# A change to a kernel

A Trainium2 kernel in Tile for eight cores. Each change is traced through the code before it is run; then its result is given, and at the end why.

## The inputs

From the reference program:

~~~python
D_MODEL = 1024
BATCH = 1
SEQ = 256
DEPTH = 1
GRID_W = 64
CTX_LEN = 256
RET_HEADS = 8
RET_QK_DIM = 128
RET_V_DIM = 256
RET_QK = RET_HEADS * RET_QK_DIM
RET_V = RET_HEADS * RET_V_DIM
RET_CHUNK = 128
ROPE_BASE = 10000.0
CONV_DIM = D_MODEL
CONV_WIDTH = 31
N_BRANCHES = 2
N_GROUPS = 4
EXPERTS_PER_GROUP = 8
N_EXPERTS = N_GROUPS * EXPERTS_PER_GROUP
EXPERT_TOP_K = 2
EXPERT_FF = 512
LN_EPS = 1e-5
ALPHA = (2.0 * DEPTH) ** 0.25
BETA = (8.0 * DEPTH) ** -0.25
Q_OFF = 0
K_OFF = Q_OFF + RET_QK
V_OFF = K_OFF + RET_QK
G_OFF = V_OFF + RET_V
GLU_OFF = G_OFF + RET_V
GATE_OFF = GLU_OFF + 2 * CONV_DIM
IN_COLS = GATE_OFF + N_BRANCHES * D_MODEL
kernel_name = 'hybrid_retention_conformer_hmoe_block'
~~~

The reference program's inputs, by name, type and shape, before any split over the cores:

~~~text
x: bfloat16 [1, 256, 1024]
c: bfloat16 [1, 1024]
ctx: bfloat16 [1, 256, 1024]
c_ctx: bfloat16 [1024]
w_ada: bfloat16 [1, 1024, 6144]
b_ada: bfloat16 [1, 6144]
w_in: bfloat16 [1, 1024, 10240]
b_in: bfloat16 [1, 10240]
ret_decay_fwd: bfloat16 [1, 8]
ret_decay_bwd: bfloat16 [1, 8]
w_ret_out: bfloat16 [1, 2048, 1024]
conv_dw: bfloat16 [1, 31, 1024]
conv_dw_b: bfloat16 [1, 1024]
conv_ln_g: bfloat16 [1, 1024]
conv_ln_b: bfloat16 [1, 1024]
w_conv_out: bfloat16 [1, 1024, 1024]
b_conv_out: bfloat16 [1, 1024]
w_mix_out: bfloat16 [1, 1024, 1024]
b_mix_out: bfloat16 [1, 1024]
ln1_g: bfloat16 [1, 1024]
ln1_b: bfloat16 [1, 1024]
w_router_grp: bfloat16 [1, 1024, 4]
b_router_grp: bfloat16 [1, 4]
w_router_exp: bfloat16 [1, 1024, 32]
b_router_exp: bfloat16 [1, 32]
w_exp_gate: bfloat16 [1, 32, 1024, 512]
w_exp_up: bfloat16 [1, 32, 1024, 512]
w_exp_down: bfloat16 [1, 32, 512, 1024]
ln2_g: bfloat16 [1, 1024]
ln2_b: bfloat16 [1, 1024]
~~~

## The kernel

This version passes the check below. Parts that the changes do not touch are left out, as marked.

~~~python
import math
import numpy as np
import ml_dtypes
import concourse.bass as bass
from concourse import mybir
BF = mybir.dt.bfloat16
F32 = mybir.dt.float32
I32 = mybir.dt.int32
AF = mybir.ActivationFunctionType
OP = mybir.AluOpType
AX = mybir.AxisListType
GROUPS = [list(range(8))]
ALPHA = 2.0 ** 0.25
EPS = 1e-5
CAP = 64
XC = 32
GATE = (1, 3, 3, 2)
CHUNKS = ((0, 512), (512, 256), (768, 256))
CORES = ("core_a", "core_b", "hbm")
def input_shard_spec():
    return {
        "w_exp_gate": (None, CORES, None, None),
# ... lines 23 to 34 left out
    }
def _rope_tables():
    t = np.arange(256)
    r = (t // 64).astype(np.float32)
    col = (t % 64).astype(np.float32)
    inv = (10000.0 ** (-np.arange(32, dtype=np.float32) / 32)).astype(np.float32)
    ang = np.concatenate([r[:, None] * inv, col[:, None] * inv], axis=-1)
    ang = np.concatenate([ang, ang], axis=-1)
    cs = np.stack([np.cos(ang).T, np.sin(ang).T], axis=1)
    return np.ascontiguousarray(cs.astype(ml_dtypes.bfloat16))
def kernel(tc, ins, outs):
    nc = tc.nc
    V, S, T, G, SP = nc.vector, nc.scalar, nc.tensor, nc.gpsimd, nc.sync
# ... lines 48 to 50 left out
    with (
        tc.tile_pool(name="sb", bufs=1) as sb,
        tc.tile_pool(name="ps", bufs=1, space=bass.MemoryType.PSUM) as psp,
    ):
        shared = {"xg": "w_ret", "zdg": "dt1", "qr1_": "gab0",
                  "msend": "ysend_b", "mxs": "ysend_a", "hsb": "sg",
                  "vt_": "s_l", "xb": "qk", "m1": "vl", "m2": "vc", "g2s": "s_c", "b2s": "qkr", "ln1_r": "ret", "ln1_sq": "ret_t",
# ... lines 58 to 60 left out
        def st(shape, dt, name):
            return sb.tile(shape, dt, name=name, tag=shared.get(name, name))
        turn = [0, 7]
        def ps(shape=None, dt=F32, name="acc"):
            tag = f"acc{turn[0] % turn[1]}"
            turn[0] += 1
            return psp.tile(shape or [128, 512], dt, name=name, tag=tag, bufs=1)
        bulk = []
        gate = [None]
        def big(out_, in_, depth=3):
            d = SP.dma_start(out=out_, in_=in_)
            if len(bulk) >= depth:
                tc.add_manual_dep(d.ins, bulk[-depth].ins.name, sync_dep, reason="limit queued bytes")
            if gate[0] is not None:
                tc.add_manual_dep(d.ins, gate[0].ins.name, sync_dep, reason="queue behind an exchange")
                gate[0] = None
            bulk.append(d)
            return d
# ... lines 79 to 87 left out
        fin = [st([128, 2, 512], BF, f"fin{n}") for n in range(2)]
        with (
            tc.collective(
                replica_groups=GROUPS,
# ... lines 92 to 95 left out
        ):
            def xchg(k, dst, pieces, **kw):
                inc = 0
                for d, s in pieces:
                    inc += cc.remote_dma_broadcast_einops(d, s, remote_sem=cc.sems[k], **kw)
                cc.wait_inc(cc.sems[k], inc, acquire=[dst])
# ... lines 102 to 136 left out
            iof = st([128, 256], F32, "iof")
            G.iota(iof[:], pattern=[[1, 256]], base=0, channel_multiplier=0, allow_small_or_imprecise_dtypes=True)
            pf = st([128, 1], F32, "pf")
            G.iota(pf[:], pattern=[[0, 1]], base=0, channel_multiplier=1, allow_small_or_imprecise_dtypes=True)
            ipi = st([128, 1], I32, "ipi")
            G.iota(ipi[:], pattern=[[0, 1]], base=0, channel_multiplier=1)
            diff = st([128, 2, 256], F32, "diff")
            G.iota(diff[:], pattern=[[-128, 2], [1, 256]], base=0, channel_multiplier=-1, allow_small_or_imprecise_dtypes=True)
            fm32 = st([128, 128], F32, "fm32")
            G.iota(fm32[:], pattern=[[0, 4], [1, 32]], base=0, channel_multiplier=0, allow_small_or_imprecise_dtypes=True)
            fd32 = st([128, 128], F32, "fd32")
            G.iota(fd32[:], pattern=[[1, 4], [0, 32]], base=0, channel_multiplier=0, allow_small_or_imprecise_dtypes=True)
            nhalf = st([128, 4], F32, "nhalf")
            G.memset(nhalf[:], -0.5)
# ... lines 151 to 164 left out
            G.memset(top[0:1, :], 1.0)
            warm = st([128, 512], BF, "warm")
            V.memset(warm[:], 0.0)
            ones_b = st([128, 256], BF, "ones_b")
            V.memset(ones_b[:], 1.0)
            ones_f = st([128, 128], F32, "ones_f")
            V.memset(ones_f[:], 1.0)
# ... lines 172 to 177 left out
            V.tensor_scalar(id_f[:], iof[:, 0:128], pf[:], None, op0=OP.is_equal)
            pmi = st([128, 2], I32, "pmi")
            V.tensor_scalar(pmi[:, 0:1], ipi[:], 15, None, op0=OP.bitwise_and)
            V.tensor_scalar(pmi[:, 1:2], ipi[:], 31, None, op0=OP.bitwise_and)
# ... lines 182 to 197 left out
            V.tensor_scalar(f16[:, 1, :], iof[:, 0:32], cols[:, 2:3], None, op0=OP.is_equal)
            def heat(n):
                p_w = ps()
                for _ in range(n):
                    T.matmul(p_w[:], warm[:, 0:128], warm[:], start=True, stop=True)
            heat(5)
            x_t = st([128, 8, 256], BF, "x_t")
            c_t = st([128, 8, 256], BF, "c_t")
            def tr_in(src, p_ts, tt):
                for k in range(8):
                    r_ = T.transpose(p_ts[k // 4][:, k % 4, 128 * tt:128 * tt + 128], src[:, tt, 128 * k:128 * k + 128], id_b[:])
                return r_
            p_xt = [ps([128, 4, 256], BF, "tr") for _ in range(2)]
            tr_in(x_sb, p_xt, 0)
            heat(2)
            p_a = ps()
            for k in range(8):
# ... lines 215 to 266 left out
            smalls += [(w_rt[:, 0:32].rearrange("p (j c) -> p j c", j=4), ins["w_router_grp"][0].rearrange("(j p n) c -> p j (n c)", j=4, n=2)),
                       (w_rt[:, 32:288].rearrange("p (j c) -> p j c", j=4), ins["w_router_exp"][0].rearrange("(j p n) c -> p j (n c)", j=4, n=2)),
                       (b_rt[:, 0:4], ins["b_router_grp"][:, :]), (b_rt[:, 4:36], ins["b_router_exp"][:, :])]
            def small(n):
                for o_, i_ in smalls[:n]:
                    SP.dma_start(out=o_, in_=i_)
                del smalls[:n]
            small(2)
            w_eg, w_eu, w_ed = {}, {}, {}
            homes = {(1, 0, 0): "x_sb", (1, 0, 1): "w_a", (1, 1, 0): "x_t", (1, 1, 1): "w_z2",
                     (2, 0, 0): "c_sb", (2, 0, 1): "we_x", (2, 1, 0): "we_y", (2, 1, 1): "c_t",
                     (3, 0, 0): "w_qk", (3, 0, 1): "w_v", (3, 1, 0): "uc_t", (3, 1, 1): "w_g"}
            early = ("w_gt", "u_t", "w_b0", "w_b1")
            todo = [(e, gu, kk) for e in range(4) for gu in range(2) for kk in range(2)] + \
                   [(0, e) for e in range(4)] + [(n, e) for n in (1, 2) for e in range(4)]
            def load(count):
                for key in todo[:count]:
                    if len(key) == 3:
                        e, gu, kk = key
                        dd, nm = (w_eg, "w_exp_gate") if gu == 0 else (w_eu, "w_exp_up")
                        t_ = f"we{e}{gu}{kk}"
                        dd[e, kk] = sb.tile([128, 4, 512], BF, name=t_, tag=homes.get(key, t_))
                        big(dd[e, kk][:], ins[nm][0, e].rearrange("(k p) c -> p k c", p=128)[:, 4 * kk:4 * kk + 4, :])
                    else:
# ... lines 291 to 293 left out
                        w_ed[key] = sb.tile([128, 4, wd], BF, name=t_, tag=early[e] if n == 0 else shared[t_])
                        big(w_ed[key][:], ins["w_exp_down"][0, e].rearrange("(k p) c -> p k c", p=128)[:, :, lo:lo + wd], 3 if n == 0 else 5)
                    small(2)
                del todo[:count]
            load(4)
            heat(3)
            p_m = ps()
            for m in range(2):
# ... lines 302 to 304 left out
            p_m4 = p_m[:, 0:32].rearrange("p (m r l) -> p m r l", m=2, l=2)
            def bias4(t_, lo):
                return t_[:, lo:lo + 8].rearrange("p (r m) -> p m r", m=2).unsqueeze(3).to_broadcast([128, 2, 4, 2])
            V.tensor_tensor(mt4[:, :, 4:8, :], p_m4[:, :, 4:8, :], bias4(bsc, 8), op=OP.add)
            V.tensor_tensor(mt4[:, :, 0:4, :], p_m4[:, :, 0:4, :], bias4(brt, 0), op=OP.add)
            u_t = st([128, 8, 256], BF, "u_t")
            uc_t = st([128, 8, 256], BF, "uc_t")
            def modul(dst, src, k, c, act):
                r = 2 * (k // 2) + c
                sc, sh = mt[:, k % 2, 8 + r:9 + r], mt[:, k % 2, r:r + 1]
                if act:
                    S.activation(dst[:, k, :], src[:, k, :], AF.Identity, scale=sc, bias=sh)
                else:
                    V.tensor_scalar(dst[:, k, :], src[:, k, :], sc, sh, op0=OP.mult, op1=OP.add)
            for k in range(8):
                modul(u_t, x_t, k, 0, k in (2, 5, 7))
            prow = st([128, 3], I32, "prow")
            V.tensor_scalar(prow[:, 2:3], ipi[:], 4, 1, op0=OP.logical_shift_right, op1=OP.logical_shift_left)
            V.tensor_scalar(prow[:, 1:2], ipi[:], 1, None, op0=OP.bitwise_and)
# ... lines 324 to 329 left out
            V.tensor_scalar(id32[:], iof[:, 0:32], pm[:, 1:2], None, op0=OP.is_equal)
            def proj_t(dst, w, act):
                for k in range(8):
                    T.matmul(dst, w[:, k, :], act[:, k, :], start=(k == 0), stop=(k == 7))
            def proj(dst, w, b, act, tt):
                for k in range(8):
                    T.matmul(dst, act[:, k, 128 * tt:128 * tt + 128], w[:, k, :], start=(k == 0), stop=False)
                T.matmul(dst, top[:], brow[:, b, :], start=False, stop=True)
            p_zb = ps()
            proj_t(p_zb[:, 0:256], w_zb, u_t)
            p_cr = ps([128, 64], BF, "tr")
            T.transpose(p_cr[:, 0:32], crow[:], id_b[0:32, 0:32])
            p_d = ps()
            T.matmul(p_d[:, 0:2], ones_b[0:1, 0:128], dec[0:1, :], start=True, stop=True)
            w_tap = st([128, 32], BF, "w_tap")
            V.tensor_copy(w_tap[:], p_cr[:, 0:32])
# ... lines 346 to 352 left out
            for cb in range(4):
                for a in range(4):
                    T.matmul(p_ws[32 * a:32 * a + 32, 8 * cb:8 * cb + 8], id_b[:, 32 * cb:32 * cb + 32],
                             w_tap[:].rearrange("p (t a) -> p t a", a=4)[:, :, a], start=True, stop=True, tile_position=(0, 32 * a))
            V.tensor_scalar(zsig[:], zsig[:], 0.5, 0.5, op0=OP.mult, op1=OP.add)
            w_st = st([128, 32], BF, "w_st")
# ... lines 359 to 373 left out
            for cb in range(4):
                p_zs = ps()
                for a in range(4):
                    T.matmul(p_zs[32 * a:32 * a + 32, 0:284], id_b[:, 32 * cb:32 * cb + 32], zp[:, a:a + 284], start=True, stop=True,
                             tile_position=(0, 32 * a))
                if cb % 2 == 0:
                    V.tensor_copy(z_st[cb][:], p_zs[:, 0:284])
                else:
                    S.copy(z_st[cb][:], p_zs[:, 0:284])
            p_k = ps()
# ... lines 384 to 394 left out
            dt1 = st([128, 2, 256], F32, "dt1")
            V.tensor_scalar(dt1[:], diff[:], 0.0, lg[:, 0:1], op0=OP.max, op1=OP.mult)
            V.tensor_scalar(dmat[:], diff[:], 0.0, lg[:, 3:4], op0=OP.min, op1=OP.mult)
            V.tensor_tensor(dmat[:], dmat[:], dt1[:], op=OP.add)
# ... lines 399 to 407 left out
            p_rot = ps()
            T.matmul(p_rot[:], rot_m[:], qk[:].rearrange("p a t -> p (a t)"), start=True, stop=True)
            p_cb = ps([128, 64], BF, "tr")
            T.transpose(p_cb[:, 0:4], crw[:], id_b[0:4, 0:4])
# ... lines 412 to 422 left out
            for n, z_ in enumerate((zc, zq)):
                for tt in range(2):
                    T.matmul(p_st[:, 2 * n + tt:2 * n + tt + 1], z_[:, 128 * tt:128 * tt + 128], ones_b[:, 0:1], start=True, stop=True)
            p_zt = ps([128, 2, 128], BF, "tr")
            for tt in range(2):
# ... lines 428 to 458 left out
            for jt in range(2):
                T.matmul(p_s[:, 256 * jt:256 * jt + 256], qkr[:, 1, 128 * jt:128 * jt + 128], qkr[:, 0, :], start=True, stop=True)
            s_l = st([128, 2, 256], BF, "s_l")
            V.tensor_tensor(s_l[:], p_s[:].rearrange("p (a t) -> p a t", a=2), dmat[:], op=OP.mult)
# ... lines 463 to 466 left out
            for jt in range(2):
                T.matmul(p_s2[:, 256 * jt:256 * jt + 256], kc[:, 128 * jt:128 * jt + 128], qkr[:, 0, :], start=True, stop=True)
            rs4 = st([128, 4], F32, "rs4")
            V.tensor_reduce(rs4[:], r_s[:].rearrange("p r f -> p f r"), axis=AX.X, op=OP.add)
            V.tensor_scalar(rs4[:], rs4[:], 1.0 / 1024.0, None, op0=OP.mult)
            zm2 = st([128, 2], F32, "zm2")
# ... lines 473 to 489 left out
            for it in range(2):
                po = p_o[:, 256 * it:256 * it + 256]
                for jt in range(2):
                    T.matmul(po, s_l[:, jt, 128 * it:128 * it + 128], vl[:, jt, :], start=(jt == 0), stop=False)
                for jt in range(2):
                    T.matmul(po, s_c[:, jt, 128 * it:128 * it + 128], vc[:, jt, :], start=False, stop=(jt == 1))
            sel_f = st([128, 4, 128], BF, "sel_f")
            for q in range(4):
# ... lines 498 to 520 left out
            ysend_b = st([128, 8, 2, 128], BF, "ysend_b")
            def y_out(dst, it, hf, lhs, w_, scale):
                p_y = ps()
                for n, l_ in enumerate(lhs):
                    T.matmul(p_y[:], l_, w_[n], start=(n == 0), stop=(n == len(lhs) - 1))
                o_ap, p_yv = dst[:, 4 * hf:4 * hf + 4, it, :], p_y[:].rearrange("p (s c) -> p s c", s=4)
                if hf == 0:
                    return V.tensor_copy(o_ap, p_yv) if scale is None else V.tensor_scalar(o_ap, p_yv, scale, None, op0=OP.mult)
                return S.copy(o_ap, p_yv) if scale is None else S.activation(o_ap, p_yv, AF.Copy, scale=scale)
            for it in range(2):
                for hf in range(2):
# ... lines 532 to 536 left out
            for k2 in range(2):
                for j in range(4):
                    k = 2 * j + k2
                    T.matmul(p_b[32 * j:32 * j + 32, :], scv[:, 0:1, k].to_broadcast([128, 32]), w_b[k // 4][:, k % 4, :],
                             start=(k2 == 0), stop=(k2 == 1 and j > 0), tile_position=(0, 32 * j))
            T.matmul(p_b[0:32, :], top[:, 0:32], bada[:], start=False, stop=True, tile_position=(0, 0))
            p_rt = ps([128, 2, 2, 128], BF, "tr")
            for it in range(2):
# ... lines 545 to 556 left out
            V.tensor_copy(m_b[:, 0, :], p_b[:])
            V.tensor_tensor(m_b[:, 1, :], p_b[:], m_b[:, 0, :], op=OP.subtract)
            xchg(4, r_b[:], [(r_b[:], m_b[0:128:32].rearrange("p l (m f) -> p (l m) f", m=2))], repeat="R p q f -> S (R p q) f")
            load(GATE[1])
            proj_t(p_gt[:, 256:512], w_gt[:, 1], u_t)
            for n in range(2):
                S.activation(gab[:, n, :], p_gt[:, 256 * n:256 * n + 256], AF.Tanh, scale=0.5, bias=bh[:, 2 + n:3 + n])
            V.tensor_scalar(gab[:], gab[:], 0.5, 0.5, op0=OP.mult, op1=OP.add)
            m1 = st([128, 256], F32, "m1")
            m2 = st([128, 256], F32, "m2")
            mgt = st([128, 256], BF, "mgt")
            mxs = st([128, 2, 1024], BF, "mxs")
            p_ys = {}
            def col_sum(r_t, h):
                p_ys[h] = ps()
                for rr in range(8):
                    T.matmul(p_ys[h][:, 0:128], r_t[:, rr, 128 * h:128 * h + 128], id_b[:], start=(rr == 0), stop=(rr == 7))
            vb = st([128, 5, 256], F32, "vb")
            for n in range(5):
                p_q = ps()
                T.matmul(p_q[:, 0:256], sel_b[:], vrow[:, n, :], start=True, stop=True)
                S.copy(vb[:, n, :], p_q[:, 0:256])
            p_x = ps()
            for j in range(4):
                T.matmul(p_x[32 * j:32 * j + 32, 0:256], id_b[0:32, 0:32], x32[:, 256 * j:256 * j + 256], start=True, stop=True,
                         tile_position=(0, 32 * j))
            xb = st([128, 256], F32, "xb")
            S.activation(xb[:], p_x[:, 0:256], AF.Copy, scale=ALPHA)
            w_rf = st([128, 8, 36], F32, "w_rf")
            V.tensor_copy(w_rf[:, :, 0:4], w_rt[:, 0:32].rearrange("p (k c) -> p k c", k=8))
            V.tensor_copy(w_rf[:, :, 4:36], w_rt[:, 32:288].rearrange("p (k c) -> p k c", k=8))
            b_rf = st([1, 36], F32, "b_rf")
            V.tensor_copy(b_rf[:], b_rt[:])
            heat(4)
            for h in range(2):
                col_sum(r_yb, h)
                V.scalar_tensor_tensor(m2[:, 128 * h:128 * h + 128], p_ys[h][:, 0:128], ccol[:, 3:4], gab[:, 1, 128 * h:128 * h + 128],
                                       op0=OP.add, op1=OP.mult)
            for h in range(2):
                col_sum(r_ya, h)
                hs = slice(128 * h, 128 * h + 128)
                V.tensor_tensor(m1[:, hs], gab[:, 0, hs], p_ys[h][:, 0:128], op=OP.mult)
                V.tensor_tensor(mgt[:, hs], m1[:, hs], m2[:, hs], op=OP.add)
            for h in range(2):
                for hf in range(2):
                    p_e = ps()
                    T.matmul(p_e[:], mgt[:, 128 * h:128 * h + 128], w_mx[:, 512 * hf:512 * hf + 512], start=True, stop=True)
                    if hf == 0:
                        V.tensor_copy(mxs[:, h, 512 * hf:512 * hf + 512], p_e[:])
                    else:
                        gate[0] = S.copy(mxs[:, h, 512 * hf:512 * hf + 512], p_e[:])
                xchg((2, 13)[h], r_mx[h][:], [(r_mx[h][:], mxs[:, h, :])], rearrange="R (S p) f -> S (R p) f")
            load(GATE[2])
            mb = st([128, 4, 256], F32, "mb")
            for q in range(3):
                p_q = ps()
                T.matmul(p_q[:, 0:256], sel_f[:, q, :], r_b[:], start=True, stop=True)
                if q == 2:
                    S.add(mb[:, q, :], p_q[:, 0:256], 1.0)
                else:
                    S.copy(mb[:, q, :], p_q[:, 0:256])
            gtm, shf, scf = (mb[:, q, :] for q in range(3))
            bmx, g1, b1, g2, b2 = (vb[:, n, :] for n in range(5))
            vt_ = st([128, 256], F32, "vt_")
            V.tensor_tensor(vt_[:], gtm, bmx, op=OP.mult)
            V.tensor_tensor(xb[:], xb[:], vt_[:], op=OP.add)
            g2s = st([128, 256], F32, "g2s")
            b2s = st([128, 256], F32, "b2s")
            V.tensor_tensor(g2s[:], g1, scf, op=OP.mult)
            V.tensor_tensor(b2s[:], b1, scf, op=OP.mult)
            V.tensor_tensor(b2s[:], b2s[:], shf, op=OP.add)
            heat(6)
            p_mx = ps()
            for h in range(2):
                for j in range(4):
                    T.matmul(p_mx[32 * j:32 * j + 32, 0:256], f16[:, h, :], r_mx[h][:, 256 * j:256 * j + 256],
                             start=(h == 0), stop=(h == 1), tile_position=(0, 32 * j))
            S.activation(expw[:], eps_r[:], AF.Exp)
            def col_norm(r, stt, eps, gain, bias, name):
                sq = st([128, 256], F32, name + "_sq")
                S.activation(sq[:], r, AF.Square, accum_out=stt[:, 1:2])
                V.tensor_scalar(stt[:, 2:3], stt[:, 0:1], -1.0, None, op0=OP.mult)
                p_n = ps()
                T.matmul(p_n[:, 0:3], ones_f[0:1, :], eps, start=True, stop=False)
                T.matmul(p_n[:, 0:3], gsum[:], stt[:, 0:3], start=False, stop=True)
                mv = st([128, 4], F32, name + "_mv")
                V.tensor_copy(mv[:, 0:3], p_n[:, 0:3])
                mv_i = V.scalar_tensor_tensor(mv[:, 3:4], mv[:, 0:1], mv[:, 2:3], mv[:, 1:2], op0=OP.mult, op1=OP.add)
                G.tensor_tensor(mv[:, 3:4], mv[:, 3:4], nhalf[:, 0:1], op=OP.pow)
                t_ = st([128, 256], F32, name + "_t")
                V.scalar_tensor_tensor(t_[:], r, mv[:, 0:1], gain, op0=OP.subtract, op1=OP.mult)
                return t_, mv, mv_i
            uf = st([128, 256], F32, "uf")
            uh = st([128, 256], BF, "uh")
            n1 = st([128, 256], F32, "ln1_r")
            stt1 = st([128, 3], F32, "ln1_st")
            V.tensor_tensor(n1[:], p_mx[:, 0:256], gtm, op=OP.mult)
            V.scalar_tensor_tensor(n1[:], n1[:], 1.0, xb[:], op0=OP.mult, op1=OP.add, accum_out=stt1[:, 0:1])
            t1, mv1, _ = col_norm(n1[:], stt1, eps_r[0:1, 0:3], g2s[:], b2s[:], "ln1")
            p_gf = [ps() for _ in range(2)]
            for j in range(4):
                T.matmul(p_gf[j // 2][:, 256 * (j % 2):256 * (j % 2) + 256], e3[:, j:j + 1].to_broadcast([128, 128]), r_b[:], start=True, stop=True)
            gtfb = st([128, 1024], BF, "gtfb")
            for hf in range(2):
                S.activation(gtfb[:, 512 * hf:512 * hf + 512], p_gf[hf][:], AF.Copy, scale=1.0 / ALPHA)
            V.scalar_tensor_tensor(uf[:], t1[:], mv1[:, 3:4], b2s[:], op0=OP.mult, op1=OP.add)
            gate[0] = V.scalar_tensor_tensor(uh[:], t1[:], mv1[:, 3:4], b2s[:], op0=OP.mult, op1=OP.add)
            xchg(5, u_all[:], [(u_all[:, :, 256 * j:256 * j + 256], uh[32 * j:32 * j + 32, :]) for j in range(4)], repeat="R (h p) f -> S (R p) h f", sizes={"h": 2})
            load(GATE[3])
            p_t = ps()
            for hf in range(2):
                T.transpose(p_t[:, 128 * hf:128 * hf + 128], uf[:].rearrange("p (c n) -> p n c", n=2)[:, hf], id_f[:])
            ut2 = st([128, 2, 128], F32, "ut2")
            V.tensor_copy(ut2[:, 0, :], p_t[:, 0:128])
            S.copy(ut2[:, 1, :], p_t[:, 128:256])
            p_l = ps()
            T.matmul(p_l[0:32, 0:36], ones_f[0:1, 0:32], b_rf[:], start=True, stop=False)
            for n in range(2):
                for j in range(4):
                    T.matmul(p_l[0:32, 0:36], ut2[:, n, 32 * j:32 * j + 32], w_rf[:, 2 * j + n, :], start=False, stop=(n == 1 and j == 3))
            p_es = [psp.tile([128, 512], F32, name=f"p_es{n}", tag=f"acc{3 + n}", bufs=1) for n in range(4)]
            for n in range(9):
                T.matmul(p_es[n % 4][:], warm[:, 0:128], warm[:], start=True, stop=n < 5)
            turn[:] = [0, 3]
            rc = st([32, 16], F32, "rc")
            V.tensor_reduce(rc[:, 0:1], p_l[0:32, 0:4], axis=AX.X, op=OP.max)
            pen = st([32, 4], F32, "pen")
            V.tensor_scalar(pen[:], p_l[0:32, 0:4], rc[:, 0:1], -1e30, op0=OP.is_lt, op1=OP.mult)
            V.tensor_scalar(rc[:, 8:9], rc[:, 0:1], -1.0, None, op0=OP.mult)
            gsm = st([32, 4], F32, "gsm")
            S.activation(gsm[:], p_l[0:32, 0:4], AF.Exp, bias=rc[:, 8:9], accum_out=rc[:, 3:4])
            elm = st([32, 4, 8], F32, "elm")
            elf = elm[:].rearrange("p g e -> p (g e)")
            V.tensor_tensor(elm[:], p_l[0:32, 4:36].rearrange("p (g e) -> p g e", g=4), pen[:].unsqueeze(2).to_broadcast([32, 4, 8]), op=OP.add)
            m8 = st([32, 8], F32, "m8")
            V.max(m8[:], elf)
            V.tensor_tensor(rc[:, 1:2], m8[:, 0:1], m8[:, 1:2], op=OP.subtract)
            S.activation(rc[:, 2:3], rc[:, 1:2], AF.Tanh, scale=0.5)
            S.activation(expw[:], eps_r[:], AF.Silu)
            V.reciprocal(rc[:, 4:5], rc[:, 3:4])
            V.tensor_scalar(rc[:, 5:6], rc[:, 4:5], 0.5, None, op0=OP.mult)
            cmb = st([32, 4, 32], F32, "cmb")
            for n in range(2):
                V.tensor_scalar(cmb[:, n, :], elf, m8[:, n:n + 1], rc[:, 5:6], op0=OP.is_equal, op1=OP.mult)
            V.tensor_tensor(cmb[:, 2, :], cmb[:, 0, :], cmb[:, 1, :], op=OP.subtract)
            V.tensor_tensor(cmb[:, 3, :], cmb[:, 0, :], cmb[:, 1, :], op=OP.add)
            gate[0] = V.scalar_tensor_tensor(cmb[:, 0, :], cmb[:, 2, :], rc[:, 2:3], cmb[:, 3, :], op0=OP.mult, op1=OP.add)
            xchg(6, w_my[:], [(w_my[:], cmb[:, 0, :])], rearrange="R (h p) (S e) -> S (R p) h e", sizes={"h": 2})
            load(99)
            msk = st([128, 2, 4], BF, "msk")
            V.tensor_scalar(msk[:], w_my[:], 0.0, None, op0=OP.is_gt)
            p_c = ps()
            mskf = msk[:].rearrange("p h e -> p (h e)")
            T.matmul(p_c[:, 0:8], tri[:], mskf, start=True, stop=False)
            T.matmul(p_c[:, 4:8], ones_b[:, 0:128], msk[:, 0, :], start=False, stop=True)
            T.matmul(p_c[0:1, 16:20], ones_b[:, 0:1], msk[:, 0, :], start=True, stop=False)
            T.matmul(p_c[0:1, 16:20], ones_b[:, 0:1], msk[:, 1, :], start=False, stop=True)
            heat(6)
            pos = st([128, 8], F32, "pos")
            V.tensor_scalar(pos[:], mskf, -1e6, 1e6, op0=OP.mult, op1=OP.add)
            V.tensor_tensor(pos[:], pos[:], p_c[:, 0:8], op=OP.add)
            P1 = st([128, 2, 4, CAP], BF, "P1")
            Pw = st([128, 2, 4, CAP], BF, "Pw")
            def one_hot(dst):
                V.tensor_tensor(dst[:].rearrange("p h e c -> p (h e) c"), iof[:, 0:CAP].unsqueeze(1).to_broadcast([128, 8, CAP]),
                                pos[:].unsqueeze(2).to_broadcast([128, 8, CAP]), op=OP.is_equal)
            one_hot(P1)
            cnt = st([1, 4], I32, "cnt")
            V.tensor_reduce(cnt[0:1, 0:1], p_c[0:1, 16:20], axis=AX.X, op=OP.max)
            V.tensor_scalar(cnt[0:1, 1:2], cnt[0:1, 0:1], XC - 1 - CAP, None, op0=OP.add)
            V.tensor_scalar(cnt[0:1, 1:2], cnt[0:1, 1:2], 5, None, op0=OP.arith_shift_right)
            NS = 4 * CAP
            xg = st([128, 8, NS], BF, "xg")
            hsb = st([128, 4, 4, CAP], BF, "hsb")
            pwt = st([128, 2, 256], BF, "pwt")
            ysl = [st([128, 2, wd], BF, f"ysl{n}") for n, (_, wd) in enumerate(CHUNKS)]
            def gather(src):
                for kk in range(4):
                    p_g = ps()
                    for k2 in range(2):
                        k = 2 * kk + k2
                        for h in range(2):
                            T.matmul(p_g[:, 256 * k2:256 * k2 + 256], u_all[:, h, 128 * k:128 * k + 128],
                                     src[:, h].rearrange("p e c -> p (e c)"), start=(h == 0), stop=(h == 1))
                    o_ap = xg[:, 2 * kk:2 * kk + 2, :]
                    i_ap = p_g[:].rearrange("p (k s) -> p k s", k=2)
                    if kk % 2 == 0:
                        V.tensor_copy(o_ap, i_ap)
                    else:
                        S.copy(o_ap, i_ap)
            def weigh(src):
                V.tensor_tensor(Pw[:].rearrange("p h e c -> p (h e) c"), src[:].rearrange("p h e c -> p (h e) c"),
                                w_my[:].rearrange("p h e -> p (h e)").unsqueeze(2).to_broadcast([128, 8, CAP]), op=OP.mult)
            def weigh_t():
                for ep in range(2):
                    p_t = ps([128, 2, 128], BF, "tr")
                    for h in range(2):
                        T.transpose(p_t[:, h, :], Pw[:, h, 2 * ep:2 * ep + 2, :].rearrange("p e c -> p (e c)"), id_b[:])
                    S.copy(pwt[:, ep, :].rearrange("p (h t) -> p h t", h=2), p_t[:])
            def gate_up(e):
                p_h = ps()
                for gu, w in ((0, w_eg), (1, w_eu)):
                    for f in range(4):
                        o_ap = p_h[:, 256 * gu + CAP * f:256 * gu + CAP * f + CAP]
                        for k in range(8):
                            T.matmul(o_ap, w[e, k // 4][:, k % 4, 128 * f:128 * f + 128], xg[:, k, CAP * e:CAP * e + CAP], start=(k == 0), stop=(k == 7))
                hsi = sb.tile([128, 256], F32, name="hsi", tag="hsi", bufs=2)
                S.activation(hsi[:], p_h[:, 0:256], AF.Silu)
                V.tensor_tensor(hsb[:, e].rearrange("p f c -> p (f c)"), hsi[:], p_h[:, 256:512], op=OP.mult)
            def down(n, ep):
                lo, wd = CHUNKS[n]
                p_d = ps()
                for f in range(4):
                    for e2 in range(2):
                        e = 2 * ep + e2
                        T.matmul(p_d[64 * e2:64 * e2 + 64, 0:wd], hsb[:, e, f, :], w_ed[n, e][:, f, :],
                                 start=(f == 0), stop=(f == 3), tile_position=(0, 64 * e2))
                V.tensor_tensor(ysl[n][:, ep, :], p_d[:, 0:wd], gtfb[:, lo:lo + wd], op=OP.mult)
            def es_ap(n, h):
                return p_es[h][:] if n == 0 else p_es[n + 1][:, 256 * h:256 * h + 256]
            def scatter(n, last):
                lo, wd = CHUNKS[n]
                for ep in range(2):
                    for h in range(2):
                        T.matmul(es_ap(n, h), pwt[:, ep, 128 * h:128 * h + 128], ysl[n][:, ep, :],
                                 start=False, stop=last and ep == 1 and (n == 0 or h == 1))
            top_cnt = nc.values_load(cnt[0:1, 0:1])
            msend = st([128, 2, 1024], BF, "msend")
            px = msend[:, 0, 0:256].rearrange("p (h e c) -> p h e c", h=2, e=4)
            htok = msend[:, 0, 512:1024]
            pwx = msend[:, 1, 0:256]
            pos2 = st([128, 8], F32, "pos2")
            def more():
                pxf = px.rearrange("p h e c -> p (h e) c")
                V.tensor_tensor(pxf, iof[:, 0:XC].unsqueeze(1).to_broadcast([128, 8, XC]), pos2[:].unsqueeze(2).to_broadcast([128, 8, XC]), op=OP.is_equal)
                for kk in range(2):
                    p_g = ps()
                    for k in range(4):
                        for h in range(2):
                            T.matmul(p_g[:, 128 * k:128 * k + 128], u_all[:, h, 512 * kk + 128 * k:512 * kk + 128 * k + 128],
                                     px[:, h].rearrange("p e c -> p (e c)"), start=(h == 0), stop=(h == 1))
                    (V.tensor_copy, S.copy)[kk](xg[:, 4 * kk:4 * kk + 4, 0:128], p_g[:].rearrange("p (k s) -> p k s", k=4))
                V.tensor_tensor(pxf, pxf, w_my[:].rearrange("p h e -> p (h e)").unsqueeze(2).to_broadcast([128, 8, XC]), op=OP.mult)
                p_gu = [ps() for _ in range(2)]
                for p_h, w in zip(p_gu, (w_eg, w_eu)):
                    for k in range(8):
                        for e in range(4):
                            T.matmul(p_h[XC * e:XC * e + XC, :], xg[:, k, XC * e:XC * e + XC], w[e, k // 4][:, k % 4, :],
                                     start=(k == 0), stop=(k == 7), tile_position=(0, XC * e))
                p_t = ps([128, 2, 128], BF, "tr")
                for h in range(2):
                    T.transpose(p_t[:, h, :], px[:, h].rearrange("p e c -> p (e c)"), id_b[:])
                S.copy(pwx, p_t[:].rearrange("p h t -> p (h t)"))
                for hf in range(2):
                    hsi = sb.tile([128, 256], F32, name="hsi", tag="hsi", bufs=2)
                    S.activation(hsi[:], p_gu[0][:, 256 * hf:256 * hf + 256], AF.Silu)
                    V.tensor_tensor(htok[:, 256 * hf:256 * hf + 256], hsi[:], p_gu[1][:, 256 * hf:256 * hf + 256], op=OP.mult)
                p_f = ps([128, 4, 128], BF, "tr")
                for f in range(4):
                    T.transpose(p_f[:, f, :], htok[:, 128 * f:128 * f + 128], id_b[:])
                S.copy(xg[:, 0:4, 128:256], p_f[:])
                def spread(n):
                    for h in range(2):
                        T.matmul(es_ap(n, h), pwx[:, 128 * h:128 * h + 128], ysl[n][:, 0, :], start=False, stop=False)
                for n in range(3):
                    lo, wd = CHUNKS[n]
                    p_d = ps()
                    for f in range(4):
                        for e in range(4):
                            T.matmul(p_d[XC * e:XC * e + XC, 0:wd], xg[:, f, 128 + XC * e:128 + XC * e + XC], w_ed[n, e][:, f, :],
                                     start=(f == 0), stop=(f == 3), tile_position=(0, XC * e))
                    V.tensor_tensor(ysl[n][:, 0, :], p_d[:, 0:wd], gtfb[:, lo:lo + wd], op=OP.mult)
                    if n:
                        spread(n - 1)
                spread(2)
                V.tensor_scalar(pos2[:], pos2[:], -float(XC), None, op0=OP.add)
            with tc.If(top_cnt > CAP + XC, preferred_fallthrough_block=False):
                V.tensor_scalar(pos2[:], pos[:], -float(CAP + XC), None, op0=OP.add)
                blocks = nc.values_load(cnt[0:1, 1:2])
                with tc.For_i(1, blocks):
                    more()
            gather(P1)
            weigh(P1)
            ah = st([128, 256], F32, "ah")
            V.scalar_tensor_tensor(ah[:], n1[:], mv1[:, 0:1], g1, op0=OP.subtract, op1=OP.mult)
            V.scalar_tensor_tensor(ah[:], ah[:], mv1[:, 3:4], b1, op0=OP.mult, op1=OP.add)
            ahh = st([128, 2, 256], BF, "ahh")
            V.tensor_copy(ahh[:, 0, :], ah[:])
            V.tensor_tensor(ahh[:, 1, :], ah[:], ahh[:, 0, :], op=OP.subtract)
            p_mo = psp.tile([128, 512], F32, name="p_mo", tag="res", bufs=1)
            for e in range(4):
                gate_up(e)
                if e == 0:
                    weigh_t()
                if e == 2:
                    for n in range(2):
                        T.matmul(p_mo[:, 0:256], id_b[:], ahh[:, n, :], start=(n == 0), stop=False)
            with tc.If(top_cnt > CAP, preferred_fallthrough_block=False):
                V.tensor_scalar(pos2[:], pos[:], -float(CAP), None, op0=OP.add)
                more()
            def send(n):
                lo, wd = CHUNKS[n]
                scatter(n, True)
                p_e0, p_e1 = es_ap(n, 0), es_ap(n, 1)
                if n == 2:
                    V.tensor_copy(msend[:, 0, lo:lo + wd], p_e0)
                else:
                    S.copy(msend[:, 0, lo:lo + wd], p_e0)
                S.copy(msend[:, 1, lo:lo + wd], p_e1)
                xchg((7, 10, 12)[n], r_m[n][:], [(r_m[n][:], msend[:, :, lo:lo + wd])], rearrange="R (S p) h f -> S (R p) h f")
            down(0, 0)
            down(0, 1)
            down(1, 0)
            send(0)
            down(1, 1)
            down(2, 0)
            send(1)
            down(2, 1)
            send(2)
            for n, (lo, wd) in enumerate(CHUNKS):
                for h in range(2):
                    for j in range(lo // 256, (lo + wd) // 256):
                        T.matmul(p_mo[32 * j:32 * j + 32, 0:256], f16[:, h, :], r_m[n][:, h, 256 * j - lo:256 * j - lo + 256],
                                 start=False, stop=(h == 1), tile_position=(0, 32 * j))
            fo = st([128, 256], BF, "fo")
            stt2 = st([128, 3], F32, "ln2_st")
            V.tensor_reduce(stt2[:, 0:1], p_mo[:, 0:256], axis=AX.X, op=OP.add)
            t2, mv2, _ = col_norm(p_mo[:, 0:256], stt2, eps_2[0:1, 0:3], g2, b2, "ln2")
            V.scalar_tensor_tensor(fo[:], t2[:], mv2[:, 3:4], b2, op0=OP.mult, op1=OP.add)
            for n in range(2):
                xchg((8, 11)[n], fin[n][:], [(fin[n][:, :, 256 * j:256 * j + 256], fo[64 * n + 32 * j:64 * n + 32 * j + 32, :]) for j in range(2)],
                     repeat="R (h p) f -> S (R p) h f", sizes={"h": 2})
            for n, q in enumerate((SP, S)):
                q.dma_start(out=out[0].rearrange("(h p) c -> p h c", p=128)[:, :, 512 * n:512 * n + 512], in_=fin[n][:])
~~~

## The check

Each version is built for the chip and then run in the instruction-level simulator with its race detector on. The run must end, and the outputs must be finite and agree with the reference within bounds. A version can fail by a data race, a semaphore race, a deadlock, NaN or inf, wrong values, a read of memory that it has not written, or a refusal by the build. The simulator fills memory that was never written with NaN and refuses most reads of bytes that still belong to an earlier tile. Tile gives a tile its slot at its first write; tiles of one tag take their slots in the order in which the code first writes them, while other ready work may be reordered; a deadlock over slots is found when the kernel is built.

## Change 1, to the kernel above

~~~diff
--- before.py
+++ after.py
@@ -709,22 +709,23 @@
             mskf = msk[:].rearrange("p h e -> p (h e)")
             T.matmul(p_c[:, 0:8], tri[:], mskf, start=True, stop=False)
             T.matmul(p_c[:, 4:8], ones_b[:, 0:128], msk[:, 0, :], start=False, stop=True)
-            T.matmul(p_c[0:1, 16:20], ones_b[:, 0:1], msk[:, 0, :], start=True, stop=False)
-            T.matmul(p_c[0:1, 16:20], ones_b[:, 0:1], msk[:, 1, :], start=False, stop=True)
-            heat(6)
+            p_n = ps()
+            for h in range(2):
+                T.matmul(p_n[0:1, 0:4], ones_b[:, 0:1], msk[:, h, :], start=(h == 0), stop=(h == 1))
             pos = st([128, 8], F32, "pos")
             V.tensor_scalar(pos[:], mskf, -1e6, 1e6, op0=OP.mult, op1=OP.add)
             V.tensor_tensor(pos[:], pos[:], p_c[:, 0:8], op=OP.add)
+            cnt = st([1, 1], I32, "cnt")
+            V.tensor_reduce(cnt[:], p_n[0:1, 0:4], axis=AX.X, op=OP.max)
+            p_h0 = ps()
+            for n in range(6):
+                T.matmul(p_h0[:], warm[:, 0:128], warm[:], start=True, stop=n < 5)
             P1 = st([128, 2, 4, CAP], BF, "P1")
             Pw = st([128, 2, 4, CAP], BF, "Pw")
             def one_hot(dst):
                 V.tensor_tensor(dst[:].rearrange("p h e c -> p (h e) c"), iof[:, 0:CAP].unsqueeze(1).to_broadcast([128, 8, CAP]),
                                 pos[:].unsqueeze(2).to_broadcast([128, 8, CAP]), op=OP.is_equal)
             one_hot(P1)
-            cnt = st([1, 4], I32, "cnt")
-            V.tensor_reduce(cnt[0:1, 0:1], p_c[0:1, 16:20], axis=AX.X, op=OP.max)
-            V.tensor_scalar(cnt[0:1, 1:2], cnt[0:1, 0:1], XC - 1 - CAP, None, op0=OP.add)
-            V.tensor_scalar(cnt[0:1, 1:2], cnt[0:1, 1:2], 5, None, op0=OP.arith_shift_right)
             NS = 4 * CAP
             xg = st([128, 8, NS], BF, "xg")
             hsb = st([128, 4, 4, CAP], BF, "hsb")
@@ -754,12 +755,20 @@
                         T.transpose(p_t[:, h, :], Pw[:, h, 2 * ep:2 * ep + 2, :].rearrange("p e c -> p (e c)"), id_b[:])
                     S.copy(pwt[:, ep, :].rearrange("p (h t) -> p h t", h=2), p_t[:])
             def gate_up(e):
-                p_h = ps()
-                for gu, w in ((0, w_eg), (1, w_eu)):
-                    for f in range(4):
-                        o_ap = p_h[:, 256 * gu + CAP * f:256 * gu + CAP * f + CAP]
-                        for k in range(8):
-                            T.matmul(o_ap, w[e, k // 4][:, k % 4, 128 * f:128 * f + 128], xg[:, k, CAP * e:CAP * e + CAP], start=(k == 0), stop=(k == 7))
+                p_h = p_h0 if e == 0 else ps()
+                def mm(gu, w, f, k, first, last):
+                    T.matmul(p_h[:, 256 * gu + CAP * f:256 * gu + CAP * f + CAP], w[e, k // 4][:, k % 4, 128 * f:128 * f + 128],
+                             xg[:, k, CAP * e:CAP * e + CAP], start=first, stop=last)
+                if e == 0:
+                    for k in range(8):
+                        for gu, w in ((0, w_eg), (1, w_eu)):
+                            for f in range(4):
+                                mm(gu, w, f, k, False, (k, gu, f) == (7, 1, 3))
+                else:
+                    for gu, w in ((0, w_eg), (1, w_eu)):
+                        for f in range(4):
+                            for k in range(8):
+                                mm(gu, w, f, k, k == 0, k == 7)
                 hsi = sb.tile([128, 256], F32, name="hsi", tag="hsi", bufs=2)
                 S.activation(hsi[:], p_h[:, 0:256], AF.Silu)
                 V.tensor_tensor(hsb[:, e].rearrange("p f c -> p (f c)"), hsi[:], p_h[:, 256:512], op=OP.mult)
@@ -780,7 +789,7 @@
                     for h in range(2):
                         T.matmul(es_ap(n, h), pwt[:, ep, 128 * h:128 * h + 128], ysl[n][:, ep, :],
                                  start=False, stop=last and ep == 1 and (n == 0 or h == 1))
-            top_cnt = nc.values_load(cnt[0:1, 0:1])
+            top_cnt = nc.values_load(cnt[:])
             msend = st([128, 2, 1024], BF, "msend")
             px = msend[:, 0, 0:256].rearrange("p (h e c) -> p h e c", h=2, e=4)
             htok = msend[:, 0, 512:1024]
@@ -832,8 +841,7 @@
                 V.tensor_scalar(pos2[:], pos2[:], -float(XC), None, op0=OP.add)
             with tc.If(top_cnt > CAP + XC, preferred_fallthrough_block=False):
                 V.tensor_scalar(pos2[:], pos[:], -float(CAP + XC), None, op0=OP.add)
-                blocks = nc.values_load(cnt[0:1, 1:2])
-                with tc.For_i(1, blocks):
+                with tc.For_i(CAP + XC, top_cnt, XC):
                     more()
             gather(P1)
             weigh(P1)
@@ -851,6 +859,7 @@
                 if e == 2:
                     for n in range(2):
                         T.matmul(p_mo[:, 0:256], id_b[:], ahh[:, n, :], start=(n == 0), stop=False)
+            down(0, 0)
             with tc.If(top_cnt > CAP, preferred_fallthrough_block=False):
                 V.tensor_scalar(pos2[:], pos[:], -float(CAP), None, op0=OP.add)
                 more()
@@ -864,7 +873,6 @@
                     S.copy(msend[:, 0, lo:lo + wd], p_e0)
                 S.copy(msend[:, 1, lo:lo + wd], p_e1)
                 xchg((7, 10, 12)[n], r_m[n][:], [(r_m[n][:], msend[:, :, lo:lo + wd])], rearrange="R (S p) h f -> S (R p) h f")
-            down(0, 0)
             down(0, 1)
             down(1, 0)
             send(0)
~~~

### Trace

1. The diff in order.
   - Count matmuls: they leave `p_c[0:1, 16:20]` for a new tile `p_n`, `[0:1, 0:4]`. `heat(6)` goes.
   - `cnt` shrinks from `[1, 4]` to `[1, 1]` and is reduced from `p_n`. Its add and shift go.
   - `p_h0 = ps()` is a new PSUM tile that receives six matmuls of `warm`.
   - `gate_up(0)` uses `p_h0` instead of a fresh tile, loops k outermost and uses no `start=True`. Experts 1 to 3 keep their loop.
   - `top_cnt` loads `cnt[:]`.
   - The overflow loop becomes `tc.For_i(CAP + XC, top_cnt, XC)`.
   - `down(0, 0)` moves ahead of the `tc.If(top_cnt > CAP)` block. It writes `ysl[0][:, 0, :]`.

2. Counts. `p_c` is opened by `tri` over columns 0:8 with `start=True`, then columns 4:8 add the h=0 total with `start=False`. The removed pair opened a second group in the same bank, after those adds. `p_n` is its own tile, with start at h=0 and stop at h=1, giving per-expert totals in four columns of partition 0. `V.tensor_reduce(cnt[:], p_n[0:1, 0:4], ...)` has one PSUM input and writes an I32 SBUF word, so VectorE may run it. `nc.values_load(cnt[:])` reads that same word. These bytes have a writer before their reader.

3. Loop bounds. Old: `blocks = (cnt + 31 - 64) >> 5`, trips `blocks - 1`. For cnt=97: 64>>5 = 2, one trip; new: 96, one trip. For cnt=128: 95>>5 = 2, one trip; new: 96 only, one trip. For cnt=129: 96>>5 = 3, two trips; new: 96 and 128, two trips. For cnt=256: 223>>5 = 6, five trips; new: 96, 128, 160, 192, 224, five trips. The removed add and shift have no other printed reader.

4. Numerics of `p_h0`. Are the accumulation bits right when no expert matmul has `start=True`? The first `warm` matmul has `start=True` over all 512 columns and 128 partitions and writes zeros, because `V.memset(warm[:], 0.0)`; the next five add zeros. The Trainium skill's page on PSUM says that a matmul without the first flag adds where the bit is set. Every bit of the bank is therefore set over zero data, and the 64-column slices `256 * gu + 64 * f` all add correctly, whatever the k order. The last is `(7, 1, 3)`, with stop. As arithmetic this hunk holds.

5. Lifetime of `p_h0`. Which tag does it take? The code sets `turn[:] = [0, 3]` after `p_l`, and the printed lines from there to `p_c` call no `ps()`. `load(99)` is partly left out, but its printed parts only queue DMAs into SBUF tiles. The sequence is then:
   - `p_c`: 0 % 3, `acc0`, turn 1.
   - `p_n`: `acc1`, turn 2.
   - `p_h0`: `acc2`, turn 3.

   Each tag has `bufs=1`. `p_h0` gets its slot at its first write, the first `warm` matmul. Its last accessors are in `gate_up(0)`: the matmuls, `S.activation(hsi[:], p_h[:, 0:256], AF.Silu)` and the `V.tensor_tensor` that reads `p_h[:, 256:512]`. `acc2` is not free until those have run.

6. The `ps()` calls traced between the write of `p_h0` and `gate_up(0)`. First is the body of `more()` under `tc.If(top_cnt > CAP + XC)`, traced once in `For_i`:
   - two `p_g`: `acc0`, `acc1`.
   - two `p_gu`: `acc2`, `acc0`.
   - `p_t`: `acc1`; `p_f`: `acc2`.
   - three `p_d`: `acc0`, `acc1`, `acc2`.

   That is nine calls, turn 12. Then `gather(P1)` makes four: kk=0 `acc0`, kk=1 `acc1`, kk=2 `acc2`, kk=3 `acc0`.

7. Could `p_gu[0]` or the `p_g` of kk=2 get `acc2` early? Each needs `p_h0` released. Take the gather alone: the kk=2 `p_g` is copied by `V.tensor_copy` into `xg[:, 4:6, :]`. `gate_up(0)` runs k = 0..7 and at k=4 reads `xg[:, 4, 0:64]`. So `p_h0` cannot be finished before the kk=2 copy, which follows the kk=2 matmuls, which need `acc2`, which is held by `p_h0`. That is a closed cycle. Rotating the start would not open it: any four successive tags modulo 3 include `acc2`.

8. Does reordering escape it? Tiles of one tag are first written in code order, and `p_h0` was written before both. The `gate_up(0)` matmuls depend through `xg` on the gather, so they cannot be hoisted above it. The conditional block meets the cycle even sooner: `p_gu[0]` wants `acc2` inside a block scheduled as one unit, while the gather writes the `xg` that `more()` reads and writes, so it comes after that block. A branch that is never taken does not help, as slots are assigned at build and the gather cycle lies outside it. In the old text the `heat(6)` tile had no later accessor, and each `p_h` was first written only after the gather, so no tile was held across it.

9. `down(0, 0)` moved. It reads `hsb[:, 0]` and `hsb[:, 1]`, written by `gate_up(0)` and `gate_up(1)`, and `w_ed[0, 0]`, `w_ed[0, 1]`. It writes `ysl[0][:, 0, :]`. Then `more()`, if taken, runs `V.tensor_tensor(ysl[n][:, 0, :], ...)` with n=0 over the same bytes and spreads them. Afterwards `send(0)` calls `scatter(0, True)`, which reads `ysl[0][:, ep, :]` with ep=0: the overflow result, with weights `pwt` that belong to the first 64 slots. With `top_cnt` above 64 that yields wrong values. The old order rewrote the bytes after the block. Whether the drawn inputs exceed 64 is not visible here.

10. Weighing. The `ysl[0]` overwrite depends on the data and could only be met in a run. The `acc2` cycle depends on no data and holds on every schedule: `p_h0` waits for `xg` from the gather, and the gather's third tile (or the conditional block's `p_gu[0]`) waits for the slot of `p_h0`. It is met first, when the build allocates slots. The forecast is a deadlock over slots found at build.

Verdict before the run: it deadlocks (chance of passing: 3 in 100).

### Result

The version deadlocked.

~~~text
concourse.bass_interp.DeadlockException: Deadlock detected!
Tile acc_1112 (needed by I-1076, BassTileConditionalBlock from kernel.py::842) is waiting for a slot of tag 'acc2' of pool 'ps' (bufs=1); all of that tag's slots are held by acc_1051.
If the tiles on a line above must be live at the same time, raise bufs= for their tag or give some of them another tag.
Core 0, ins I-1256, InstMatmult from kernel.py::740 deadlocked waiting for instruction I-1195, InstMatmult from kernel.py::835 to start in instruction I-1256
Core 0, ins I-1256, InstMatmult from kernel.py::740 deadlocked waiting for instruction I-1076, BassTileConditionalBlock from kernel.py::842 to start in instruction I-1256
Core 0, ins I-1257, InstMatmult from kernel.py::740 deadlocked waiting for instruction I-1195, InstMatmult from kernel.py::835 to start in instruction I-1257
Core 0, ins I-1257, InstMatmult from kernel.py::740 deadlocked waiting for instruction I-1256, InstMatmult from kernel.py::740 to start in instruction I-1257
Core 0, ins I-1258, InstMatmult from kernel.py::740 deadlocked waiting for instruction I-1257, InstMatmult from kernel.py::740 to start in instruction I-1258
Core 0, ins I-1260, InstTensorCopy from kernel.py::745 deadlocked waiting for instruction I-1199, InstMatmult from 
~~~

## Trying a fix

Steps 7 and 8 found this: `acc_1051` is `p_h0`, holding `acc2`; `acc_1112`, needed by conditional block I-1076 (line 842), is its `p_gu[0]`. `p_h0` needs a bank outside the rotation: `res`, idle until `p_mo`. Step 9's `ysl[0]` overwrite also needs mending, in `more()`.

~~~diff
--- before.py
+++ after.py
@@ -718,5 +718,5 @@
             cnt = st([1, 1], I32, "cnt")
             V.tensor_reduce(cnt[:], p_n[0:1, 0:4], axis=AX.X, op=OP.max)
-            p_h0 = ps()
+            p_h0 = psp.tile([128, 512], F32, name="p_h0", tag="res", bufs=1)
             for n in range(6):
                 T.matmul(p_h0[:], warm[:, 0:128], warm[:], start=True, stop=n < 5)
@@ -827,5 +827,5 @@
                 def spread(n):
                     for h in range(2):
-                        T.matmul(es_ap(n, h), pwx[:, 128 * h:128 * h + 128], ysl[n][:, 0, :], start=False, stop=False)
+                        T.matmul(es_ap(n, h), pwx[:, 128 * h:128 * h + 128], ysl[n][:, 1, :], start=False, stop=False)
                 for n in range(3):
                     lo, wd = CHUNKS[n]
@@ -835,5 +835,5 @@
                             T.matmul(p_d[XC * e:XC * e + XC, 0:wd], xg[:, f, 128 + XC * e:128 + XC * e + XC], w_ed[n, e][:, f, :],
                                      start=(f == 0), stop=(f == 3), tile_position=(0, XC * e))
-                    V.tensor_tensor(ysl[n][:, 0, :], p_d[:, 0:wd], gtfb[:, lo:lo + wd], op=OP.mult)
+                    V.tensor_tensor(ysl[n][:, 1, :], p_d[:, 0:wd], gtfb[:, lo:lo + wd], op=OP.mult)
                     if n:
                         spread(n - 1)
~~~

No tile of the rotation now spans the gather, and `p_mo` is first written after `gate_up(0)` has released `res`. The bank total stays eight. `more()` stages in half 1 of each `ysl`, which `down(n, 1)` writes only after the block, so `down(0, 0)` survives. The remaining risks are a left-out long-lived user of `res` and the runtime loop with step 32, whose lowering the deadlock may have hidden. Both look small. Chance of passing: 86 in 100.

The patched version passed the check.

The run confirms that `p_h0` on `res` cures the slot deadlock. `p_mo` now waits for the last read of `p_h0`, which stands earlier in the code. No part of the change is given up. That `res` is "idle until `p_mo`" rests in part on left-out lines. The `ysl` hunk was not tested alone, and the result does not show whether the block was taken; the patched version was not run on a chip.

## Why change 1 failed

The check's rule decides it: a tile takes its slot at its first write, and it keeps the slot until its last accessor has run. A tile that holds a slot must therefore not need, for its later accesses, anything that waits for that same slot. Here `p_h0` holds `acc2`, the conditional block waits for `acc2`, the gather (line 740) waits for the block, and the matmuls of `gate_up(0)` into `p_h0` wait for the gather. Before the change, the tile of `heat(6)` had no reader, and the `p_h` of `gate_up(0)` was first written after the gather, so `xg` was ready.

On a chip. The build stops while the instructions are being ordered, so no program exists and nothing reaches a chip.

The trace in hindsight. The forecast was right; steps 5 to 8 decided it. The thirteen `ps()` calls, turn 12 after `more()` and the loop trips of step 3 hold. One sentence of step 4 is false: all six `warm` matmuls carry `start=True`, so the last five do not add zeros but clear the bits and overwrite with zeros. The bank still ends with every bit set over zeros, so the conclusion of that step holds. The last words of step 8, "no tile was held across it", are true only of the three rotating tags: the four `p_es` tiles are held across the gather, on `acc3` to `acc6`, which the rotation no longer uses there.

The result settles that the build meets the conditional block first, as step 8 allowed. Step 5 noted that `load(99)` is partly left out; the message fits the `acc2` that the step assumed.

The fault of step 9 is mended in the patched version: `more()` stages in half 1 of `ysl`, which `down(n, 1)` rewrites only after the block. That fault and its repair are read from the code. The deadlock came before any values, and the pass does not show that `top_cnt` exceeded 64.

To carry over. When a tile is first written early and used again later, count every allocation of its tag up to its last access. If one of them needs the slot that the tile holds, and a later access of the tile depends on that user, directly or through other work, the slots form a ring.
